# Dense FFN up-projections: one full-bank matmul over the stacked high and low activations, halves summed on the Vector engine

A Trainium2 kernel in raw Bass, reviewed for correctness before it was run.

## The reference

~~~python
import math
import jax, jax.numpy as jnp
from jax import lax
import numpy as np
D_MODEL = 1024
BATCH = 1
SEQ = 256
DEPTH = 2
CHUNK = 64
N_MIXERS = 2
N_A = (DEPTH + 1) // 2
N_B = DEPTH // 2
NORM_EPS = 1e-6
MLA_HEADS = 8
QK_NOPE = 128
QK_ROPE = 64
QK_HEAD = QK_NOPE + QK_ROPE
V_HEAD = 128
Q_LORA = 384
KV_LORA = 256
ROPE_BASE = 10000.0
Q_BLOCK = 128
LRU_WIDTH = D_MODEL
LRU_HEADS = 8
LRU_BLOCK = LRU_WIDTH // LRU_HEADS
CONV_WIDTH = 4
LRU_C = 8.0
DENSE_FF = 2816
N_EXPERTS = 8
TOP_K = 2
EXPERT_FF = 3584
MAX_POS_OFFSET = 8192
kernel_name = "hybrid_mla_rglru_moe_stream_encoder"
def rms_norm(x, g):
    x32 = x.astype(jnp.float32)
    y = x32 * lax.rsqrt(jnp.mean(x32 * x32, axis=-1, keepdims=True) + NORM_EPS)
    return (y * g.astype(jnp.float32)).astype(x.dtype)
def rope_tables(positions):
    inv = 1.0 / (ROPE_BASE ** (jnp.arange(0, QK_ROPE, 2, dtype=jnp.float32) / QK_ROPE))
    ang = positions.astype(jnp.float32)[..., None] * inv
    return jnp.cos(ang), jnp.sin(ang)
def apply_rope(x, cos, sin):
    x32 = x.astype(jnp.float32)
    half = QK_ROPE // 2
    x1, x2 = x32[..., :half], x32[..., half:]
    c = cos[:, :, None, :]
    s = sin[:, :, None, :]
    return jnp.concatenate([x1 * c - x2 * s, x1 * s + x2 * c], axis=-1).astype(x.dtype)
def chunk_causal_attention(q, k, v):
    b, s, h, dq = q.shape
    nb = s // Q_BLOCK
    scale = 1.0 / math.sqrt(dq)
    q_blocks = q.reshape(b, nb, Q_BLOCK, h, dq).transpose(1, 0, 2, 3, 4)
    key_chunk = jnp.arange(s) // CHUNK
    def one_block(args):
        qb, blk = args
        q_chunk = (blk * Q_BLOCK + jnp.arange(Q_BLOCK)) // CHUNK
        mask = key_chunk[None, :] <= q_chunk[:, None]
        sc = jnp.einsum('bqhd,bkhd->bhqk', qb, k, preferred_element_type=jnp.float32) * scale
        sc = jnp.where(mask[None, None], sc, -jnp.inf)
        p = jax.nn.softmax(sc, axis=-1)
        return jnp.einsum('bhqk,bkhd->bqhd', p.astype(v.dtype), v)
    out = lax.map(one_block, (q_blocks, jnp.arange(nb)))
    return out.transpose(1, 0, 2, 3, 4).reshape(b, s, h, v.shape[-1])
def mla_mixer(x, cos, sin, w_in, g_qa, w_qb, g_kva, w_kvb, g_qn, g_kn, w_o):
    b, s, _ = x.shape
    hcat = x @ w_in
    cq = hcat[..., :Q_LORA]
    ckv = hcat[..., Q_LORA:Q_LORA + KV_LORA]
    k_rope = hcat[..., Q_LORA + KV_LORA:]
    q = (rms_norm(cq, g_qa) @ w_qb).reshape(b, s, MLA_HEADS, QK_HEAD)
    kv = (rms_norm(ckv, g_kva) @ w_kvb).reshape(b, s, MLA_HEADS, QK_NOPE + V_HEAD)
    k_nope, v = kv[..., :QK_NOPE], kv[..., QK_NOPE:]
    k = jnp.concatenate(
        [k_nope, jnp.broadcast_to(k_rope[:, :, None, :], (b, s, MLA_HEADS, QK_ROPE))], axis=-1)
    q = rms_norm(q, g_qn)
    k = rms_norm(k, g_kn)
    q = jnp.concatenate([q[..., :QK_NOPE], apply_rope(q[..., QK_NOPE:], cos, sin)], axis=-1)
    k = jnp.concatenate([k[..., :QK_NOPE], apply_rope(k[..., QK_NOPE:], cos, sin)], axis=-1)
    o = chunk_causal_attention(q, k, v)
    return o.reshape(b, s, MLA_HEADS * V_HEAD) @ w_o
def rglru_mixer(x, w_in, b_in, conv_w, conv_b, w_gate_a, b_gate_a, w_gate_i, b_gate_i,
                lam, w_out, b_out):
    b, s, _ = x.shape
    hcat = x @ w_in + b_in
    gate_branch = jax.nn.gelu(hcat[..., :LRU_WIDTH], approximate=True)
    xb = hcat[..., LRU_WIDTH:]
    xp = jnp.pad(xb, ((0, 0), (CONV_WIDTH - 1, 0), (0, 0)))
    xc = conv_b + xp[:, 0:s] * conv_w[0]
    for j in range(1, CONV_WIDTH):
        xc = xc + xp[:, j:j + s] * conv_w[j]
    xh = xc.reshape(b, s, LRU_HEADS, LRU_BLOCK)
    r = jax.nn.sigmoid(jnp.einsum('bshi,hij->bshj', xh, w_gate_a) + b_gate_a).reshape(b, s, LRU_WIDTH)
    i = jax.nn.sigmoid(jnp.einsum('bshi,hij->bshj', xh, w_gate_i) + b_gate_i).reshape(b, s, LRU_WIDTH)
    log_a = LRU_C * r.astype(jnp.float32) * jax.nn.log_sigmoid(lam.astype(jnp.float32))
    a = jnp.exp(log_a)
    mult = jnp.sqrt(-jnp.expm1(2.0 * log_a))
    u = mult * (i * xc).astype(jnp.float32)
    def step(h_prev, inp):
        a_t, u_t = inp
        h_new = a_t * h_prev + u_t
        return h_new, h_new
    h0 = jnp.zeros((b, LRU_WIDTH), jnp.float32)
    _, hs = lax.scan(step, h0, (a.transpose(1, 0, 2), u.transpose(1, 0, 2)))
    y = hs.transpose(1, 0, 2).astype(x.dtype)
    return (y * gate_branch) @ w_out + b_out
def dense_swiglu(x, w1, w3, w2):
    return (jax.nn.silu(x @ w1) * (x @ w3)) @ w2
def moe_swiglu(x, w_router, b_router, w1, w3, w2):
    b, s, d = x.shape
    t = x.reshape(b * s, d)
    logits = jnp.dot(t, w_router, preferred_element_type=jnp.float32) + b_router.astype(jnp.float32)
    top_val, top_idx = lax.top_k(logits, TOP_K)
    top_w = jax.nn.softmax(top_val, axis=-1)
    gates = jnp.sum(jax.nn.one_hot(top_idx, N_EXPERTS, dtype=jnp.float32) * top_w[..., None], axis=1)
    out = jnp.zeros_like(t)
    for e in range(N_EXPERTS):
        he = jax.nn.silu(t @ w1[e]) * (t @ w3[e])
        out = out + gates[:, e:e + 1].astype(t.dtype) * (he @ w2[e])
    return out.reshape(b, s, d)
def _normal(k, shape, fan_in):
    return jax.random.normal(k, shape, jnp.float32) * (float(fan_in) ** -0.5)
def _gain(k, shape):
    return 1.0 + 0.02 * jax.random.normal(k, shape, jnp.float32)
def _bias(k, shape, scale=0.02):
    return scale * jax.random.normal(k, shape, jnp.float32)
def setup_inputs(seed: int = 0) -> dict:
    key = jax.random.key(seed)
    ks = jax.random.split(key, 40)
    d = D_MODEL
    x = jax.random.normal(ks[0], (BATCH, SEQ, d), jnp.float32)
    offset = jax.random.randint(ks[1], (BATCH, 1), 0, MAX_POS_OFFSET)
    positions = (jnp.arange(SEQ, dtype=jnp.int32)[None, :] + offset).astype(jnp.int32)
    norm_mix = _gain(ks[2], (DEPTH, d))
    norm_ffn = _gain(ks[3], (DEPTH, d))
    mla_w_in = _normal(ks[4], (N_A, d, Q_LORA + KV_LORA + QK_ROPE), d)
    mla_g_qa = _gain(ks[5], (N_A, Q_LORA))
    mla_w_qb = _normal(ks[6], (N_A, Q_LORA, MLA_HEADS * QK_HEAD), Q_LORA)
    mla_g_kva = _gain(ks[7], (N_A, KV_LORA))
    mla_w_kvb = _normal(ks[8], (N_A, KV_LORA, MLA_HEADS * (QK_NOPE + V_HEAD)), KV_LORA)
    mla_g_qn = _gain(ks[9], (N_A, QK_HEAD))
    mla_g_kn = _gain(ks[10], (N_A, QK_HEAD))
    mla_w_o = _normal(ks[11], (N_A, MLA_HEADS * V_HEAD, d), MLA_HEADS * V_HEAD)
    lru_w_in = _normal(ks[12], (N_B, d, 2 * LRU_WIDTH), d)
    lru_b_in = _bias(ks[13], (N_B, 2 * LRU_WIDTH))
    lru_conv_w = _normal(ks[14], (N_B, CONV_WIDTH, LRU_WIDTH), CONV_WIDTH)
    lru_conv_b = _bias(ks[15], (N_B, LRU_WIDTH))
    lru_w_gate_a = _normal(ks[16], (N_B, LRU_HEADS, LRU_BLOCK, LRU_BLOCK), LRU_BLOCK)
    lru_b_gate_a = _bias(ks[17], (N_B, LRU_HEADS, LRU_BLOCK))
    lru_w_gate_i = _normal(ks[18], (N_B, LRU_HEADS, LRU_BLOCK, LRU_BLOCK), LRU_BLOCK)
    lru_b_gate_i = _bias(ks[19], (N_B, LRU_HEADS, LRU_BLOCK))
    u = jax.random.uniform(ks[20], (N_B, LRU_WIDTH), jnp.float32, minval=0.9, maxval=0.999)
    sig = u ** (1.0 / LRU_C)
    lru_lambda = jnp.log(sig) - jnp.log1p(-sig)
    lru_w_out = _normal(ks[21], (N_B, LRU_WIDTH, d), LRU_WIDTH)
    lru_b_out = _bias(ks[22], (N_B, d))
    ffn_w1 = _normal(ks[23], (N_A, d, DENSE_FF), d)
    ffn_w3 = _normal(ks[24], (N_A, d, DENSE_FF), d)
    ffn_w2 = _normal(ks[25], (N_A, DENSE_FF, d), DENSE_FF)
    moe_w_router = _normal(ks[26], (N_B, d, N_EXPERTS), d)
    moe_b_router = _bias(ks[27], (N_B, N_EXPERTS), 0.01)
    moe_w1 = _normal(ks[28], (N_B, N_EXPERTS, d, EXPERT_FF), d)
    moe_w3 = _normal(ks[29], (N_B, N_EXPERTS, d, EXPERT_FF), d)
    moe_w2 = _normal(ks[30], (N_B, N_EXPERTS, EXPERT_FF, d), EXPERT_FF)
    return {
        "x": x, "positions": positions, "norm_mix": norm_mix, "norm_ffn": norm_ffn,
        "mla_w_in": mla_w_in, "mla_g_qa": mla_g_qa, "mla_w_qb": mla_w_qb,
        "mla_g_kva": mla_g_kva, "mla_w_kvb": mla_w_kvb, "mla_g_qn": mla_g_qn,
        "mla_g_kn": mla_g_kn, "mla_w_o": mla_w_o,
        "lru_w_in": lru_w_in, "lru_b_in": lru_b_in, "lru_conv_w": lru_conv_w,
        "lru_conv_b": lru_conv_b, "lru_w_gate_a": lru_w_gate_a, "lru_b_gate_a": lru_b_gate_a,
        "lru_w_gate_i": lru_w_gate_i, "lru_b_gate_i": lru_b_gate_i, "lru_lambda": lru_lambda,
        "lru_w_out": lru_w_out, "lru_b_out": lru_b_out,
        "ffn_w1": ffn_w1, "ffn_w3": ffn_w3, "ffn_w2": ffn_w2,
        "moe_w_router": moe_w_router, "moe_b_router": moe_b_router,
        "moe_w1": moe_w1, "moe_w3": moe_w3, "moe_w2": moe_w2,
    }
def reference(x, positions, norm_mix, norm_ffn,
              mla_w_in, mla_g_qa, mla_w_qb, mla_g_kva, mla_w_kvb, mla_g_qn, mla_g_kn, mla_w_o,
              lru_w_in, lru_b_in, lru_conv_w, lru_conv_b, lru_w_gate_a, lru_b_gate_a,
              lru_w_gate_i, lru_b_gate_i, lru_lambda, lru_w_out, lru_b_out,
              ffn_w1, ffn_w3, ffn_w2,
              moe_w_router, moe_b_router, moe_w1, moe_w3, moe_w2):
    cos, sin = rope_tables(positions)
    for i in range(DEPTH):
        j = i // N_MIXERS
        xn = rms_norm(x, norm_mix[i])
        if i % N_MIXERS == 0:
            x = x + mla_mixer(xn, cos, sin, mla_w_in[j], mla_g_qa[j], mla_w_qb[j], mla_g_kva[j],
                              mla_w_kvb[j], mla_g_qn[j], mla_g_kn[j], mla_w_o[j])
        else:
            x = x + rglru_mixer(xn, lru_w_in[j], lru_b_in[j], lru_conv_w[j], lru_conv_b[j],
                                lru_w_gate_a[j], lru_b_gate_a[j], lru_w_gate_i[j], lru_b_gate_i[j],
                                lru_lambda[j], lru_w_out[j], lru_b_out[j])
        xn = rms_norm(x, norm_ffn[i])
        if i % 2 == 0:
            x = x + dense_swiglu(xn, ffn_w1[j], ffn_w3[j], ffn_w2[j])
        else:
            x = x + moe_swiglu(xn, moe_w_router[j], moe_b_router[j], moe_w1[j], moe_w3[j], moe_w2[j])
    return x
_drawn_inputs = setup_inputs
def setup_inputs(seed=0):
    import zlib
    import numpy as np
    out = dict(_drawn_inputs(seed))
    spreads = {}
    factors = {'mla_g_qa': 4.572,
     'mla_g_qn': 3.667,
     'mla_g_kn': 4.612,
     'lru_b_gate_a': 31.0,
     'lru_b_gate_i': 19.208,
     'moe_b_router': 8.0}
    for name, (base, spread) in spreads.items():
        noise = np.random.default_rng([zlib.crc32(name.encode()), seed]).standard_normal(out[name].shape)
        drawn = base * np.exp(spread * noise) if base else spread * noise
        out[name] = __import__('jax').numpy.asarray(drawn.astype(out[name].dtype))
    for name, factor in factors.items():
        out[name] = (out[name] * factor).astype(out[name].dtype)
    return out
~~~

## The kernel before

This version passed the check below.

Parts that the change does not touch are left out, as marked.

~~~python
from contextlib import ExitStack
import numpy as np
import concourse.bass as bass
from concourse import mybir
ALU = mybir.AluOpType
ACT = mybir.ActivationFunctionType
AX = mybir.AxisListType
F32 = mybir.dt.float32
F32R = mybir.dt.float32r
I32 = mybir.dt.int32
U32 = mybir.dt.uint32
P = 128
BANK = 512
SBUF_BASE, SBUF_END = 16512, 229344
NORM_EPS = 1e-6
ROPE_BASE = 10000.0
UNIT = 2048
RAW_SLOTS = 14
ATT_SLOTS = 5
HI_SLOTS = 6
AHEAD = 5
MOE_AHEAD = 3
GROUP = 2
NEG = -1.0e30
MISS = 1000.0
TWO_PI_A = 6.28125
TWO_PI_B = round((2 * np.pi - TWO_PI_A) * 2 ** 21) / 2 ** 21
TWO_PI_C = float(2 * np.pi - TWO_PI_A - TWO_PI_B)
ROUND_MAGIC = 12582912.0
PI_FLOOR = 3.1415925
# ... lines 31 to 55 left out
def encoder_trunk(nc, x, positions, norm_mix, norm_ffn, mla_w_in, mla_g_qa, mla_w_qb, mla_g_kva,
# ... lines 57 to 60 left out
    _, SEQ, D = x.shape
    TT = SEQ // P
    KD = D // P
    Q_LORA, KV_LORA = mla_g_qa.shape[1], mla_g_kva.shape[1]
    QK_HEAD = mla_g_qn.shape[1]
    HEADS = mla_w_qb.shape[2] // QK_HEAD
    V_HEAD = mla_w_o.shape[1] // HEADS
    NOPE = mla_w_kvb.shape[2] // HEADS - V_HEAD
    ROPE = QK_HEAD - NOPE
    HALF = ROPE // 2
    CAT = mla_w_in.shape[2]
    LAT = (Q_LORA + KV_LORA) // P
    KQ, KKV = Q_LORA // P, KV_LORA // P
    FF = ffn_w1.shape[2]
    LRU_HEADS, E = lru_w_gate_a.shape[1], moe_w1.shape[1]
    EFF = moe_w1.shape[3]
# ... lines 77 to 84 left out
    U_WIN = [add((0, rows_of(w_in, 2 * i, 2))) for i in range(KD // 2)]
    U_KV = [add((0, rows_of(w_kvb, 0, KKV, slice(i * 1024, (i + 1) * 1024)))) for i in range(2)]
    U_Q = [add((0, rows_of(w_qb, 0, KQ, slice(i * BANK, (i + 1) * BANK)))) for i in range(3)]
    U_WO = [add((0, rows_of(w_o, 2 * i, 2))) for i in range(4)]
    N_ATT = len(units)
    FSTEPS = FF // 256
# ... lines 91 to 100 left out
    LSTEPS = LRU_HEADS // 2
    U_X = [add((0, rows_of(lru_w_in[0], 0, KD, slice(D + s * 256, D + (s + 1) * 256)))) for s in range(LSTEPS)]
    U_GA = add((0, lru_w_gate_a[0].rearrange("h i j -> i h j")),
               (LRU_HEADS * P, lru_w_gate_i[0].rearrange("h i j -> i h j")))
    U_G = [add((0, rows_of(lru_w_in[0], 0, KD, slice(s * 256, (s + 1) * 256)))) for s in range(LSTEPS)]
    U_O = [add((0, rows_of(lru_w_out[0], 2 * s, 2))) for s in range(LSTEPS)]
    N_PRE = len(units)
    width = [max(c + p.shape[1] * p.shape[2] for c, p in u) for u in units]
    CHUNK = 2 * BANK
    MCOLS = [(c, min(CHUNK, EFF - c)) for c in range(0, EFF, CHUNK)]
    MSTEPS = len(MCOLS)
    assert EFF % BANK == 0 and MCOLS[-1][1] == BANK and D == CHUNK and E % GROUP == 0
    OVERFLOWS = 2 * SEQ // (P + 1)
# ... lines 114 to 129 left out
    N_BODY = len(body_units)
    UPS = [KD // (UNIT // w) for c0, w in MCOLS]
    DOWNS = [w // (2 * P) for c0, w in MCOLS]
    TURN_AT = [M_W1[t + 1, 1 if UPS[t + 1] > 2 else 0] for t in range(MSTEPS - 1)] + [M_W2[MSTEPS - 2, 1]]
    assert N_BODY % RAW_SLOTS == 0 and N_BODY % MOE_AHEAD == 0 and AHEAD < HI_SLOTS
    OCC = N_BODY // RAW_SLOTS
    order = ([N_ATT % ATT_SLOTS] + list(range(ATT_SLOTS, RAW_SLOTS))
             + [(N_ATT + i) % ATT_SLOTS for i in range(1, ATT_SLOTS)])
    FAR_SLOTS = RAW_SLOTS - ATT_SLOTS
    KEPT = LSTEPS - 1
    def slot_of(g):
        if g < N_ATT:
            return g % ATT_SLOTS
        return order[(g - N_ATT if g < N_PRE else g - N_ATT + KEPT) % RAW_SLOTS]
    landed_at, count = [], [0] * RAW_SLOTS
    for g, parts in enumerate(units):
        count[slot_of(g)] += 16 * len(parts)
        landed_at.append(count[slot_of(g)])
    for g in range(N_PRE, N_PRE + MOE_AHEAD):
        landed_at.append(count[slot_of(g)] + 16)
        width.append(UNIT)
    slot_count = list(count)
    sbuf = Region(nc, SBUF_BASE, SBUF_END - SBUF_BASE)
    res = sbuf.take("residual", [P, TT, D])
    act_hi = sbuf.take("act_hi", [P, KD * SEQ], F32R)
    act_lo = sbuf.take("act_lo", [P, KD * SEQ], F32R)
    mid = sbuf.skip(18432)
    raw_region = sbuf.skip(RAW_SLOTS * UNIT * 4)
    hi_region = sbuf.skip(HI_SLOTS * UNIT * 4)
    w_hi = [Region(nc, hi_region.base + (i - N_PRE) % HI_SLOTS * UNIT * 4, UNIT * 4).take(f"w_hi{i}", [P, UNIT], F32R)
            for i in range(HI_SLOTS)]
    raw = [Region(nc, raw_region.base + i * UNIT * 4, UNIT * 4).take(f"w_raw{i}", [P, UNIT])
           for i in range(RAW_SLOTS)]
    w_lo = [Region(nc, raw_region.base + i * UNIT * 4, UNIT * 4).take(f"w_lo{i}", [P, UNIT], F32R)
            for i in range(RAW_SLOTS)]
    ident = sbuf.take("ident", [P, P])
    rows = sbuf.take("vector_rows", [P, P])
    lam = [sbuf.take(f"lam{i}", [P, LRU_HEADS]) for i in range(6)]
    cols = sbuf.take("vector_cols", [P, P])
    ones = sbuf.take("ones", [P, P])
    before = sbuf.take("before", [P, P])
    slot_ids = sbuf.take("slot_ids", [P, 2 * P])
    expert_ids = sbuf.take("expert_ids", [P, E])
    w_router = sbuf.take("w_router", [P, KD, E])
    b_router = sbuf.take("b_router", [P, E])
    sumsq = sbuf.take("sumsq", [P, 8])
    rstd = sbuf.take("rstd", [P, 8])
    minus_half = sbuf.take("minus_half", [P, 16])
    rank = sbuf.take("rank", [P, TT, E])
    gates = sbuf.take("gates", [P, TT, E])
    keys, keys_down, key_at = sbuf.take("keys", [P, E]), sbuf.take("keys_down", [P, E]), sbuf.take("key_at", [P, E], U32)
    top_keys = sbuf.take("top_keys", [P, E], I32)
    top_experts = sbuf.take("top_experts", [P, E], I32)
    slot_gate = sbuf.take("slot_gate", [P, 1])
    decay = sbuf.take("decay", [P, 2, LRU_HEADS])
    def over(base, size):
        return Region(nc, base, size)
    m = over(mid.base, 18432)
    trig = [m.take(f"trig{i}", [P, TT, HALF]) for i in range(4)]
    m = over(mid.base + 8192, 18432 - 8192)
    xn = m.take("x_normed", [P, TT, D])
    m = over(mid.base, 18432)
    kr = m.take("k_rope", [P, TT, HEADS, ROPE])
    qr = m.take("q_rope", [P, TT, HEADS, ROPE])
    rope_t = [m.take(f"rope_t{i}", [P, TT, HEADS, HALF]) for i in range(4)]
    junk = over(mid.base + 8192, 8192).take("squares", [P, UNIT])
    m = over(mid.base, 18432)
    f_h = [m.take(f"ffn_h{i}", [P, BANK]) for i in range(2)]
    f_hi = m.take("ffn_h_hi", [P, BANK], F32R)
    f_lo = m.take("ffn_h_lo", [P, BANK], F32R)
    m = over(mid.base, 18432)
    xpad = m.take("xb_padded", [P, 2, SEQ + 4])
    lc_hi = m.take("lru_hi", [P, 2, SEQ], F32R)
    lc_lo = m.take("lru_lo", [P, 2, SEQ], F32R)
    homes = [m.at] + [raw_region.base + slot_of(N_PRE - RAW_SLOTS + s) * UNIT * 4 for s in range(KEPT)]
    xc, ra, iu, tm, ly_hi, ly_lo = [], [], [], [], [], []
    for s, home in enumerate(homes):
        m = over(home, UNIT * 4)
        for bufs, name in ((xc, "xb_conv"), (ra, "r_then_a"), (iu, "i_then_y"), (tm, "t_then_mult")):
            bufs.append(m.take(f"{name}{s}", [P, 2, SEQ]))
        ly_hi.append(over(home + 2048, 2048).take(f"lru_y_hi{s}", [P, 2, SEQ], F32R))
        ly_lo.append(over(home + 6144, 2048).take(f"lru_y_lo{s}", [P, 2, SEQ], F32R))
    a_squared = gate = xc
    m = over(mid.base, 18432)
    rx = m.take("router_x", [P, TT, D])
    rxT = m.take("router_xT", [P, KD, SEQ])
    rsm = [m.take(f"router_small{i}", [P, TT, 8]) for i in range(10)]
    ridx = m.take("router_idx", [P, TT, 8], U32)
    m = over(mid.base, 18432)
    selT = m.take("select_T", [P, SEQ], F32R)
    e_h = m.take("expert_h", [P, CHUNK])
    hT_hi = m.take("expert_hT_hi", [P, CHUNK], F32R)
    hT_lo = m.take("expert_hT_lo", [P, CHUNK], F32R)
    m = over(hi_region.base + MOE_AHEAD * UNIT * 4, (HI_SLOTS - MOE_AHEAD) * UNIT * 4)
    in_hi = m.take("expert_in_hi", [P, KD, GROUP * P], F32R)
    in_lo = m.take("expert_in_lo", [P, KD, GROUP * P], F32R)
# ... lines 226 to 262 left out
    R_MIX, R_FFN, R_QA, R_KVA, R_QN, R_KN, R_BIN, R_CW, R_CB, R_BA, R_BI, R_LAM, R_BO, R_GR = (
# ... lines 264 to 278 left out
    with ctx:
        ps = ctx.enter_context(nc.psum_tensor("ps", [P, 8, BANK], F32))
        def sem(name):
            return ctx.enter_context(nc.semaphore(name))
# ... lines 283 to 300 left out
        cat_ready = sem("cat_ready")
        cat_sq = sem("cat_sq")
        lat_rstd, lat_turned = sem("lat_rstd"), sem("lat_turned")
        lat_hi_ready, lat_lo_ready = sem("lat_hi_ready"), sem("lat_lo_ready")
        kv0_copied, kv1_copied, q_copied = sem("kv0_copied"), sem("kv1_copied"), sem("q_copied")
        kn0_scaled = sem("kn0_scaled")
        head_sq, head_sq_act, head_rstd = sem("head_sq"), sem("head_sq_act"), sem("head_rstd")
        kq_normed, kq_turned = sem("kq_normed"), sem("kq_turned")
        kqT_act, kqT_dve = sem("kqT_act"), sem("kqT_dve")
        scores_ready, smax_ready, exp_ready = sem("scores_ready"), sem("smax_ready"), sem("exp_ready")
        probs_ready, probs_turned, probsT_ready = (
            sem("probs_ready"), sem("probs_turned"), sem("probsT_ready"))
        pv_ready, o_hi_ready, o_lo_ready = sem("pv_ready"), sem("o_hi_ready"), sem("o_lo_ready")
        f_silu, f_h_ready, f_hi_ready, f_lo_ready = (
            sem("f_silu"), sem("f_h_ready"), sem("f_hi_ready"), sem("f_lo_ready"))
        gates_done = sem("gates_done")
        xb_ready, conv_ready, xc_hi_ready, xc_lo_ready = (
            sem("xb_ready"), sem("conv_ready"), sem("xc_hi_ready"), sem("xc_lo_ready"))
        gate_ready, sig_ready, at_ready, v_ready, mult_ready = (
            sem("gate_ready"), sem("sig_ready"), sem("at_ready"), sem("v_ready"), sem("mult_ready"))
        y_ready, y_hi_ready, y_lo_ready = sem("y_ready"), sem("y_hi_ready"), sem("y_lo_ready")
        lam_exp, lam_ready = sem("lam_exp"), sem("lam_ready")
        w_gained = sem("w_gained")
        gain_rows, rx_ready, rx_turned, rxT_ready = (
            sem("gain_rows"), sem("rx_ready"), sem("rx_turned"), sem("rxT_ready"))
        tok_hi_ready, tok_lo_ready = sem("tok_hi_ready"), sem("tok_lo_ready")
        logits_ready, top_ready, top_exp, mask_ready, ranks_ready, routed = (
            sem("logits_ready"), sem("top_ready"), sem("top_exp"), sem("mask_ready"),
            sem("ranks_ready"), sem("routed"))
        sel_ready, gathered, selT_turned = sem("sel_ready"), sem("gathered"), sem("selT_turned")
        in_hi_ready, in_lo_ready = sem("in_hi_ready"), sem("in_lo_ready")
# ... lines 332 to 339 left out
        R_PRE = 3 * 2 * TT
# ... lines 341 to 360 left out
        TURNS = sum(w // BANK for _, w in MCOLS)
        IN_BANKS = KD * GROUP * P // BANK
# ... lines 363 to 375 left out
        def _(sp):
# ... lines 377 to 379 left out
            for g, parts in enumerate(units):
                if g <= N_ATT:
                    if g >= ATT_SLOTS:
                        sp.wait_ge(unit_used, g - ATT_SLOTS + 1)
                elif g <= N_ATT + FAR_SLOTS:
                    sp.wait_ge(pv_ready, HEADS)
                else:
                    sp.wait_ge(unit_used, g - RAW_SLOTS + 1)
                for c0, src in parts:
                    n, w = src.shape[1], src.shape[2]
                    dst = raw[slot_of(g)][:, c0:c0 + n * w].rearrange("p (k n) -> p k n", k=n)
                    sp.dma_start(dst, src).then_inc(raw_landed[slot_of(g)], 16)
            def one_pass(base, d, e):
                one = slice(e, e + 1) if isinstance(e, int) else bass.ds(e, 1)
                w1, w3, w2 = (w[0, one] for w in (moe_w1, moe_w3, moe_w2))
                for u, (name, k0, n, c0, w) in enumerate(body_units):
# ... lines 396 to 398 left out
                    if isinstance(base, int) and base + d * N_BODY + u < RAW_SLOTS:
                        sp.wait_ge(unit_used, min(N_PRE + u - RAW_SLOTS + KEPT + 1, N_PRE))
                    else:
                        sp.wait_ge(unit_used, base + (d * N_BODY + N_PRE + u - RAW_SLOTS + 1))
                    sp.dma_start(dst, src.rearrange("o (k p) n -> p (o k) n", p=P)).then_inc(raw_landed[slot], 16)
            def body(n, e, off):
                base = held(sp, n * N_BODY)
# ... lines 406 to 417 left out
        def _(pool):
            own = Chain(pool, pool_own)
            def power(dst, src, n, scale, bias, done):
                own.link(pool.tensor_scalar(dst, src, scale, bias, ALU.mult, ALU.add))
                pool.tensor_tensor(dst, dst, minus_half[:, 0:n], ALU.pow).then_inc(done, 1)
            def norm(i):
                pool.wait_ge(sq_act, i + 1)
# ... lines 425 to 478 left out
        def _(pe):
            def product(dst, a, b, start, stop):
                pe.matmul(dst, a[0], b[0], start=start, stop=False)
                pe.matmul(dst, a[0], b[1], start=False, stop=False)
# ... lines 483 to 486 left out
            def token_block(k, i):
                return tuple(t[:, k * SEQ + i * P:k * SEQ + (i + 1) * P] for t in acts)
            def tokens(k):
                return tuple(t[:, k * SEQ:(k + 1) * SEQ] for t in acts)
            def cols_of(g, c0, n):
                return tuple(t[:, c0:c0 + n] for t in split_ap(g))
            def use(g):
# ... lines 494 to 512 left out
            for j, g in enumerate(U_WIN):
                use(g)
                for kk in range(2):
                    k = 2 * j + kk
                    pe.wait_ge(act_lo_ready, k + 1)
                    for i in range(TT):
                        for c in range(2):
                            w = CAT // 2
                            ins = product(ps[:, 2 * i + c, 0:w], token_block(k, i),
                                          cols_of(g, kk * CAT + c * w, w), k == 0, k == KD - 1)
                ins.then_inc(unit_used, 1)
            pe.wait_ge(vec_landed, 16 * (len(vectors) + 1))
            pe.transpose(ps[:, 7, 0:P], rows[:], ident[:])
# ... lines 526 to 534 left out
            for j, g in enumerate(U_KV):
# ... lines 536 to 538 left out
                for i in range(TT):
                    for c in range(2):
                        for k in range(KKV):
                            ins = product(ps[:, 4 * j + 2 * i + c, :],
                                          parts(lat, slice(None), KQ + k, slice(i * P, (i + 1) * P)),
                                          cols_of(g, k * 1024 + c * BANK, BANK), k == 0, k == KKV - 1)
                ins.then_inc(unit_used, 1)
            for j, g in enumerate(U_Q):
                use(g)
                for i in range(TT):
                    pe.wait_ge(kv1_copied if j == 1 else kv0_copied, 2 * i + (6 if j == 2 else 2))
                    for k in range(KQ):
                        ins = product(ps[:, 2 * j + i, :],
                                      parts(lat, slice(None), k, slice(i * P, (i + 1) * P)),
                                      cols_of(g, k * BANK, BANK), k == 0, k == KQ - 1)
                ins.then_inc(unit_used, 1)
            pe.wait_ge(kv0_copied, 8)
            pe.wait_ge(kv1_copied, 8)
            pe.wait_ge(q_copied, 6)
            for b in range(12):
# ... lines 559 to 562 left out
                elif b >= 8:
                    pe.wait_ge(kq_normed, 3 if b < 10 else 5)
                    pe.wait_ge(kqT_act, b // 2 - 3)
                    pe.wait_ge(kqT_dve, b // 2 - 3)
# ... lines 567 to 602 left out
            def values(h):
# ... lines 604 to 608 left out
                pe.matmul(ps[:, 6 + h % 2, P:SEQ], vt[:, 1, h, :], prT[h % 2][:, SEQ:3 * P],
                          start=False, stop=True).then_inc(pv_ready, 1)
            for h in range(HEADS + 3):
                if h < HEADS:
# ... lines 613 to 617 left out
            def into_residual(g, chunk_parts, first, last):
                use(g)
                if last:
                    for i in range(TT):
                        for c in range(2):
                            for kk in range(2):
                                ins = product(ps[:, 2 * i + c, :], chunk_parts(kk, i),
                                              cols_of(g, kk * D + c * BANK, BANK), first and kk == 0, kk == 1)
                            ins.then_inc(unit_used if (i, c) == (TT - 1, 1) else sum_ready, 1)
                    return
                for kk in range(2):
                    for i in range(TT):
                        a = chunk_parts(kk, i)
                        for c in range(2):
                            ins = product(ps[:, 2 * i + c, :], a, cols_of(g, kk * D + c * BANK, BANK),
                                          first and kk == 0, False)
                ins.then_inc(unit_used, 1)
            for j, g in enumerate(U_WO):
                pe.wait_ge(o_lo_ready, 2 * j + 2)
                into_residual(g, lambda kk, i: token_block(2 * j + kk, i), j == 0, j == 3)
            turn_norm(1)
            def ffn_up(g, s, which):
                use(g)
                for c in range(2):
                    for k in range(KD):
                        if s == 0 and which == 0 and c == 0:
                            pe.wait_ge(act_lo_ready, KD + k + 1)
                        ins = product(ps[:, 4 + 2 * (s % 2) + which, c * SEQ:(c + 1) * SEQ],
                                      cols_of(g, k * 256 + c * P, P), tokens(k), k == 0, k == KD - 1)
                ins.then_inc(unit_used, 1)
            def ffn_down(s):
                pe.wait_ge(f_lo_ready, s + 1)
                if s == 0:
                    pe.wait_ge(res_ready, 4)
                into_residual(U_F2[s], lambda kk, i: (f_hi[:, kk * SEQ + i * P:kk * SEQ + (i + 1) * P],
                                                      f_lo[:, kk * SEQ + i * P:kk * SEQ + (i + 1) * P]),
                              s == 0, s == FSTEPS - 1)
            for s in range(FSTEPS + 1):
                if s < FSTEPS:
                    if s == 0:
                        pe.wait_ge(act_lo_ready, KD + 2)
                    if s >= 2:
                        pe.wait_ge(f_h_ready, s - 1)
                    ffn_up(U_F1[s], s, 0)
                if s:
                    ffn_down(s - 1)
                if s < FSTEPS:
                    ffn_up(U_F3[s], s, 1)
            turn_norm(2)
            def lru_in(g, bank, counted=True):
                use(g)
                for c in range(2):
                    for k in range(KD):
                        if g == U_X[0] and c == 0:
                            pe.wait_ge(act_lo_ready, 2 * KD + k + 1)
                        ins = product(ps[:, bank, c * SEQ:(c + 1) * SEQ],
                                      cols_of(g, k * 256 + c * P, P), tokens(k), k == 0, k == KD - 1)
                if counted:
                    ins.then_inc(unit_used, 1)
            def lru_out(s):
                pe.wait_ge(y_lo_ready, s + 1)
                into_residual(U_O[s], lambda kk, i: (ly_hi[s][:, kk, i * P:(i + 1) * P], ly_lo[s][:, kk, i * P:(i + 1) * P]),
                              False, s == LSTEPS - 1)
            def lru_gates(s, done, count):
                if s == 0:
# ... lines 683 to 685 left out
                for a in range(2):
                    for c in range(2):
                        ins = product(ps[:, 6 + a, c * SEQ:(c + 1) * SEQ],
                                      cols_of(U_GA, (a * LRU_HEADS + 2 * s + c) * P, P),
                                      (lc_hi[:, c, :], lc_lo[:, c, :]), True, True)
                ins.then_inc(done, count)
# ... lines 692 to 762 left out
            def scatter(base, number):
                pe.wait_ge(selT_ready, number)
                for i in range(TT):
                    for b in range(2):
# ... lines 767 to 769 left out
                        pe.matmul(ps[:, 2 + 2 * i + b, :], selT[:, i * P:(i + 1) * P], y_lo[b][:],
                                  start=False, stop=True).then_inc(scattered, 1)
            def one_pass(bases, d, e, kind):
                u_base, t_base, v_base, h_base, s_base, n, g_base, gs_base = bases
# ... lines 774 to 793 left out
                def up(table, t, first_bank):
                    c0, w = MCOLS[t]
                    for j in range(UPS[t]):
                        u = table[t, j]
                        split(u)
                        if t == 0 and table is M_W1 and j < 2:
                            pe.wait_ge(in_lo_ready, g_base + (2 if j == 0 else IN_BANKS))
                        name, k0, nk, _, _ = body_units[u]
                        for k in range(nk):
                            kk = k0 + k
                            a = (in_hi[:, kk, col:col + P], in_lo[:, kk, col:col + P])
                            for b in range(w // BANK):
                                ins = product(ps[:, first_bank + b, :], a, cols_of(N_PRE + u, k * w + b * BANK, BANK),
                                              kk == 0, kk == KD - 1)
                        ins.then_inc(unit_used, 1)
                        if u == M_W1[0, 1]:
                            if kind != "extra":
# ... lines 811 to 815 left out
                def down(t):
                    for j in range(DOWNS[t]):
# ... lines 818 to 820 left out
                        for k in range(2):
                            c = 2 * j + k
                            for b in range(2):
                                ins = product(ps[:, 4 + b, :], (hT_hi[:, c * P:(c + 1) * P], hT_lo[:, c * P:(c + 1) * P]),
                                              cols_of(N_PRE + u, k * D + b * BANK, BANK),
                                              t == 0 and c == 0, t == MSTEPS - 1 and c == 3)
                        ins.then_inc(unit_used, 1)
                        if u == TURN_AT[MSTEPS - 1]:
                            turn(MSTEPS - 1)
# ... lines 830 to 859 left out
        def _(act):
            split = [0]
            def hi(g):
# ... lines 863 to 865 left out
                if g >= HI_SLOTS:
                    act.wait_ge(unit_used, g - HI_SLOTS + 1)
                act.activation(w_hi[hi_slot(g)][:, 0:width[g]], raw[slot_of(g)][:, 0:width[g]],
                               ACT.Copy).then_inc(hi_ready, 1)
# ... lines 870 to 886 left out
            for g in range(6):
                hi(g)
            act.wait_ge(unit_used, U_WIN[-1] + 1)
            for i in range(TT):
                act.wait_ge(rstd_ready, 1)
# ... lines 892 to 911 left out
            def copy_kv(j):
                act.wait_ge(unit_used, U_KV[j] + 1)
                for c in range(2):
                    src = ps[:, 4 * j + c, :].rearrange("p (h d) -> p h d", h=2)
# ... lines 916 to 918 left out
                    act.activation(vt[:, 0, h:h + 2, :], src[:, :, NOPE:], ACT.Copy,
                                   scale=rstd[:, 4:5]).then_inc(kv0_copied, 1)
            def head_squares(which, src, width, squares):
                for h in range(HEADS):
                    act.activation(squares[:, h * width:(h + 1) * width], src[:, 0, h, :], ACT.Square,
                                   accum_out=ssh[:, which, h:h + 1]).then_inc(head_sq_act, 1)
            act.wait_ge(lat_rstd, 1)
            copy_kv(0)
# ... lines 927 to 931 left out
            for j in range(3):
                hi(9 + j)
                act.wait_ge(unit_used, U_Q[j] + 1)
                for i in range(TT):
                    q_flat = qn[:, i, :, :].rearrange("p h d -> p (h d)")
# ... lines 937 to 974 left out
            def head_hi(h):
                act.wait_ge(pv_ready, h + 1)
                act.activation(act_hi[:, h * SEQ:(h + 1) * SEQ], ps[:, 6 + h % 2, 0:SEQ],
                               ACT.Copy).then_inc(o_hi_ready, 1)
            for h in range(HEADS + 3):
                if h < HEADS:
                    exps(h)
                if 2 <= h < HEADS + 2:
                    probs_T(h - 2)
                if h >= 3:
                    head_hi(h - 3)
            for g in range(12, 17):
                hi(g)
            norm_squares(1)
            norm_apply(1)
            hi(17)
            norm_hi(1, R_FFN)
            def f_gate(s):
                b = 4 + 2 * (s % 2)
                act.wait_ge(unit_used, U_F1[s] + 1)
                act.activation(f_h[s % 2][:], ps[:, b, :], ACT.Silu).then_inc(f_silu, 1)
            def f_split(s):
                act.wait_ge(f_h_ready, s + 1)
                act.activation(f_hi[:], f_h[s % 2][:], ACT.Copy).then_inc(f_hi_ready, 1)
            hi(N_ATT + AHEAD)
            f_gate(0)
            hi(N_ATT + AHEAD + 1)
            f_split(0)
            act.wait_ge(lam_ready, 1)
            act.activation(lam[1][:], lam[0][:], ACT.Exp).then_inc(lam_exp, 1)
            for s in range(1, FSTEPS):
                hi(U_F1[s] + AHEAD)
                f_gate(s)
                hi(U_F1[s] + AHEAD + 1)
                f_split(s)
                hi(U_F1[s] + AHEAD + 2)
            norm_squares(2)
            norm_apply(2)
            norm_hi(2, R_MIX + KD)
            def x_work(s):
                act.wait_ge(unit_used, U_X[s] + 1)
                if s:
                    act.wait_ge(conv_ready, 2 * s)
# ... lines 1018 to 1024 left out
            def sigmoids(s):
                if s < LSTEPS - 1:
                    act.wait_ge(gates_done, s + 1)
                else:
                    act.wait_ge(unit_used, U_G[0] + 1)
                for a, dst in enumerate((ra[s], iu[s])):
                    for c in range(2):
# ... lines 1032 to 1045 left out
            def gelu(s):
                act.wait_ge(unit_used, U_G[s] + 1)
                for c in range(2):
                    b = R_BIN + 2 * s + c
# ... lines 1050 to 1096 left out
            for i in range(TT):
                act.wait_ge(rx_ready, 2 * (i + 1))
                act.activation(act_hi[:, i * D:(i + 1) * D], rx[:, i, :], ACT.Copy).then_inc(tok_hi_ready, 1)
            act.wait_ge(top_ready, 1)
            act.activation(rsm[3][:, :, 0:1], rsm[2][:, :, 0:1], ACT.Exp).then_inc(top_exp, 1)
# ... lines 1102 to 1108 left out
            def one_pass(bases, d, l_base, kind):
                u_base, t_base, v_base, h_base, s_base, n, g_base, gs_base = bases
                u0, t0, v0, h0 = d * N_BODY + N_PRE, d * MSTEPS, d * TURNS, d * 2
                def hi_of(u):
                    slot = slot_of(N_PRE + u)
                    landed = slot_count[slot] + 16 * (d * OCC + u // RAW_SLOTS + 1)
                    act.wait_ge(raw_landed[slot], l_base + landed)
                    act.wait_ge(unit_used, u_base + (u0 + u - MOE_AHEAD + 1))
                    act.activation(w_hi[hi_slot(N_PRE + u)][:], raw[slot][:], ACT.Copy).then_inc(hi_ready, 1)
                def silu(t):
                    w = MCOLS[t][1]
                    act.wait_ge(unit_used, u_base + (u0 + M_W1[t, UPS[t] - 1] + 1))
                    act.activation(e_h[:, 0:w], ps[:, 0:w // BANK, :].rearrange("p b n -> p (b n)"),
                                   ACT.Silu).then_inc(silu_ready, 1)
                def turned(t):
                    for b in range(MCOLS[t][1] // BANK):
# ... lines 1125 to 1146 left out
                if kind in ("mid", "next"):
                    for u in range(MOE_AHEAD - 1):
                        hi_of(N_BODY + u)
                act.wait_ge(unit_used, u_base + (u0 + N_BODY))
                act.wait_ge(gate_col_ready, n + (d + 1))
                for b in range(2):
# ... lines 1153 to 1167 left out
        def _(dve):
# ... lines 1169 to 1236 left out
            def rope(x1, x2, o1, o2, shape, done=None):
# ... lines 1238 to 1243 left out
                for ins in (dve.tensor_tensor(o1, t[0], t[1], ALU.subtract),
                            dve.tensor_tensor(o2, t[2], t[3], ALU.add)):
                    ins.then_inc(done, 1) if done else own.step(ins)
                own.settle()
            kshape = [P, TT, 1, HALF]
# ... lines 1249 to 1253 left out
            def copy_kv(j):
                dve.wait_ge(unit_used, U_KV[j] + 1)
                for c in range(2):
                    src = ps[:, 4 * j + 2 + c, :].rearrange("p (h d) -> p h d", h=2)
# ... lines 1258 to 1326 left out
            def head_lo(h):
                dve.wait_ge(o_hi_ready, h + 1)
                at = slice(h * SEQ, (h + 1) * SEQ)
                dve.tensor_tensor(act_lo[:, at], ps[:, 6 + h % 2, 0:SEQ], act_hi[:, at].bitcast(F32),
                                  ALU.subtract).then_inc(o_lo_ready, 1)
            dve.wait_ge(head_rstd, 2)
# ... lines 1333 to 1339 left out
            def add_residual(last_unit, n):
                for i in range(TT):
                    for c in range(2):
                        if (i, c) == (TT - 1, 1):
                            dve.wait_ge(unit_used, last_unit + 1)
                        else:
                            dve.wait_ge(sum_ready, 3 * n + 2 * i + c + 1)
                        at = slice(c * BANK, (c + 1) * BANK)
                        dve.tensor_tensor(res[:, i, at], res[:, i, at], ps[:, 2 * i + c, :], ALU.add).then_inc(res_ready, 1)
            for g in range(12, 17):
                lo(g)
            add_residual(U_WO[-1], 0)
            norm_scale(1)
            norm_apply(1)
            norm_lo(1, R_FFN)
            lo(17)
            def f_mult(s):
                b = 4 + 2 * (s % 2)
                h = f_h[s % 2][:]
                dve.wait_ge(unit_used, U_F3[s] + 1)
                dve.wait_ge(f_silu, s + 1)
                dve.tensor_tensor(h, h, ps[:, b + 1, :], ALU.mult).then_inc(f_h_ready, 1)
                dve.wait_ge(f_hi_ready, s + 1)
                dve.tensor_tensor(f_lo[:], f_h[s % 2][:], f_hi[:].bitcast(F32), ALU.subtract).then_inc(f_lo_ready, 1)
            lo(N_ATT + AHEAD)
            f_mult(0)
            lo(N_ATT + AHEAD + 1)
            dve.wait_ge(small_landed, 32)
            for k in range(KD):
                r = R_FFN + KD + k
                dve.tensor_scalar(w_router[:, k, :], w_router[:, k, :], cols[:, r:r + 1], None,
                                  ALU.mult).then_inc(w_gained, 1)
            absl, z, d, w, w2, acc = lam
            lam_cols = cols[:, R_LAM:R_LAM + LRU_HEADS]
            own.link(dve.tensor_scalar(d[:], lam_cols, -1.0, None, ALU.mult))
            dve.tensor_tensor(absl[:], lam_cols, d[:], ALU.min).then_inc(lam_ready, 1)
            dve.wait_ge(lam_exp, 1)
            own.link(dve.tensor_scalar(d[:], z[:], 2.0, None, ALU.add))
            own.link(dve.reciprocal(d[:], d[:]))
            own.link(dve.tensor_tensor(w[:], z[:], d[:], ALU.mult))
            own.link(dve.tensor_tensor(w2[:], w[:], w[:], ALU.mult))
            own.link(dve.memset(acc[:], 2.0 / 19))
            for k in range(17, 0, -2):
                own.link(dve.tensor_tensor(acc[:], acc[:], w2[:], ALU.mult))
                own.link(dve.tensor_scalar(acc[:], acc[:], 2.0 / k, None, ALU.add))
            own.link(dve.tensor_tensor(acc[:], acc[:], w[:], ALU.mult))
            own.link(dve.tensor_scalar(d[:], cols[:, R_LAM:R_LAM + LRU_HEADS], 0.0, None, ALU.min))
            own.link(dve.tensor_tensor(d[:], d[:], acc[:], ALU.subtract))
            own.step(dve.tensor_scalar(decay[:, 0, :], d[:], -8.0, None, ALU.mult))
            own.link(dve.tensor_scalar(decay[:, 1, :], d[:], 8.0, None, ALU.mult))
            for s in range(1, FSTEPS):
                lo(U_F1[s] + AHEAD)
                lo(U_F1[s] + AHEAD + 1)
                f_mult(s)
                if s < FSTEPS - 1:
                    lo(U_F1[s] + AHEAD + 2)
            add_residual(U_F2[FSTEPS - 1], 1)
            norm_scale(2)
            norm_apply(2)
            norm_lo(2, R_MIX + KD)
            lo(U_F1[FSTEPS - 1] + AHEAD + 2)
            own.link(dve.memset(xpad[:, :, 0:3], 0.0))
            def conv(s):
                dve.wait_ge(xb_ready, 2 * (s + 1))
                for c in range(2):
                    h = 2 * s + c
                    def tap(j):
                        return cols[:, R_CW + j * KD + h:R_CW + j * KD + h + 1]
                    own.step(dve.tensor_scalar(xc[s][:, c, :], xpad[:, c, 0:SEQ], tap(0), cols[:, R_CB + h:R_CB + h + 1],
                                               ALU.mult, ALU.add))
                own.settle()
                for j in range(1, 4):
                    for c in range(2):
                        h = 2 * s + c
                        w_j = cols[:, R_CW + j * KD + h:R_CW + j * KD + h + 1]
                        ins = dve.scalar_tensor_tensor(out=xc[s][:, c, :], in0=xpad[:, c, j:j + SEQ], scalar=w_j,
                                                       in1=xc[s][:, c, :], op0=ALU.mult, op1=ALU.add)
                        ins.then_inc(conv_ready, 1) if j == 3 else own.step(ins)
                    own.settle()
            def conv_lo(s):
# ... lines 1420 to 1545 left out
            def one_pass(bases, d, e, off, kind):
# ... lines 1547 to 1553 left out
                def mult(t):
                    w = MCOLS[t][1]
                    dve.wait_ge(unit_used, u_base + (u0 + M_W3[t, UPS[t] - 1] + 1))
                    dve.wait_ge(silu_ready, t_base + (t0 + t + 1))
                    dve.tensor_tensor(e_h[:, 0:w], e_h[:, 0:w], ps[:, 2:2 + w // BANK, :].rearrange("p b n -> p (b n)"),
# ... lines 1559 to 1622 left out
_INS = ["x", "positions", "norm_mix", "norm_ffn", "mla_w_in", "mla_g_qa", "mla_w_qb", "mla_g_kva", "mla_w_kvb",
# ... lines 1624 to 1626 left out
def kernel(**inputs):
# ... lines 1628 to 1636 left out
    args = [nc.dram_tensor(name, a.shape, _mybir.dt.from_np(a.dtype), kind="ExternalInput").ap()
            for name, a in arrays.items()]
    shape = inputs["x"].shape
    args.append(nc.dram_tensor("out_dram", shape, _mybir.dt.float32, kind="ExternalOutput").ap())
# ... lines 1641 to 1643 left out
~~~

## The change

Each up-projection used three split-precision matmuls of 256 columns per contraction step. The new form streams the high and low activations together as one 512-column moving operand against the high weights. It then adds the low-weight term into the first half of the bank with a second, 256-column matmul. A Vector-engine reduction folds the two halves into SBUF, so Silu and the gate multiply read SBUF rather than PSUM. The gate and up products take fixed bank pairs 4–5 and 6–7, handed back to the TensorEngine through two new semaphores.

~~~diff
--- before.py
+++ after.py
@@ -152,8 +152,9 @@
     sbuf = Region(nc, SBUF_BASE, SBUF_END - SBUF_BASE)
     res = sbuf.take("residual", [P, TT, D])
     act_hi = sbuf.take("act_hi", [P, KD * SEQ], F32R)
     act_lo = sbuf.take("act_lo", [P, KD * SEQ], F32R)
+    act_both = Region(nc, sbuf.at - 2 * KD * SEQ * 4, 2 * KD * SEQ * 4).take("act_both", [P, 2, KD * SEQ], F32R)
     mid = sbuf.skip(18432)
     raw_region = sbuf.skip(RAW_SLOTS * UNIT * 4)
     hi_region = sbuf.skip(HI_SLOTS * UNIT * 4)
     w_hi = [Region(nc, hi_region.base + (i - N_PRE) % HI_SLOTS * UNIT * 4, UNIT * 4).take(f"w_hi{i}", [P, UNIT], F32R)
@@ -196,8 +197,9 @@
     m = over(mid.base, 18432)
     f_h = [m.take(f"ffn_h{i}", [P, BANK]) for i in range(2)]
     f_hi = m.take("ffn_h_hi", [P, BANK], F32R)
     f_lo = m.take("ffn_h_lo", [P, BANK], F32R)
+    f_b = over(mid.base + 16384, 2048).take("ffn_up", [P, BANK])
     m = over(mid.base, 18432)
     xpad = m.take("xb_padded", [P, 2, SEQ + 4])
     lc_hi = m.take("lru_hi", [P, 2, SEQ], F32R)
     lc_lo = m.take("lru_lo", [P, 2, SEQ], F32R)
@@ -312,8 +314,9 @@
             sem("probs_ready"), sem("probs_turned"), sem("probsT_ready"))
         pv_ready, o_hi_ready, o_lo_ready = sem("pv_ready"), sem("o_hi_ready"), sem("o_lo_ready")
         f_silu, f_h_ready, f_hi_ready, f_lo_ready = (
             sem("f_silu"), sem("f_h_ready"), sem("f_hi_ready"), sem("f_lo_ready"))
+        f_a_summed, f_b_summed = sem("f_a_summed"), sem("f_b_summed")
         gates_done = sem("gates_done")
         xb_ready, conv_ready, xc_hi_ready, xc_lo_ready = (
             sem("xb_ready"), sem("conv_ready"), sem("xc_hi_ready"), sem("xc_lo_ready"))
         gate_ready, sig_ready, at_ready, v_ready, mult_ready = (
@@ -638,13 +641,17 @@
             turn_norm(1)
             def ffn_up(g, s, which):
                 use(g)
                 for c in range(2):
+                    bank = 4 + 2 * which + c
                     for k in range(KD):
                         if s == 0 and which == 0 and c == 0:
                             pe.wait_ge(act_lo_ready, KD + k + 1)
-                        ins = product(ps[:, 4 + 2 * (s % 2) + which, c * SEQ:(c + 1) * SEQ],
-                                      cols_of(g, k * 256 + c * P, P), tokens(k), k == 0, k == KD - 1)
+                        w = cols_of(g, k * 256 + c * P, P)
+                        pe.matmul(ps[:, bank, :].rearrange("p (j t) -> p j t", j=2), w[0],
+                                  act_both[:, :, k * SEQ:(k + 1) * SEQ], start=k == 0, stop=k == KD - 1)
+                        ins = pe.matmul(ps[:, bank, 0:SEQ], w[1], act_hi[:, k * SEQ:(k + 1) * SEQ],
+                                        start=False, stop=k == KD - 1)
                 ins.then_inc(unit_used, 1)
             def ffn_down(s):
                 pe.wait_ge(f_lo_ready, s + 1)
                 if s == 0:
@@ -655,14 +662,16 @@
             for s in range(FSTEPS + 1):
                 if s < FSTEPS:
                     if s == 0:
                         pe.wait_ge(act_lo_ready, KD + 2)
-                    if s >= 2:
-                        pe.wait_ge(f_h_ready, s - 1)
+                    else:
+                        pe.wait_ge(f_a_summed, s)
                     ffn_up(U_F1[s], s, 0)
                 if s:
                     ffn_down(s - 1)
                 if s < FSTEPS:
+                    if s:
+                        pe.wait_ge(f_b_summed, s)
                     ffn_up(U_F3[s], s, 1)
             turn_norm(2)
             def lru_in(g, bank, counted=True):
                 use(g)
@@ -989,11 +998,10 @@
             norm_apply(1)
             hi(17)
             norm_hi(1, R_FFN)
             def f_gate(s):
-                b = 4 + 2 * (s % 2)
-                act.wait_ge(unit_used, U_F1[s] + 1)
-                act.activation(f_h[s % 2][:], ps[:, b, :], ACT.Silu).then_inc(f_silu, 1)
+                act.wait_ge(f_a_summed, s + 1)
+                act.activation(f_h[s % 2][:], f_h[s % 2][:], ACT.Silu).then_inc(f_silu, 1)
             def f_split(s):
                 act.wait_ge(f_h_ready, s + 1)
                 act.activation(f_hi[:], f_h[s % 2][:], ACT.Copy).then_inc(f_hi_ready, 1)
             hi(N_ATT + AHEAD)
@@ -1352,17 +1360,25 @@
             norm_scale(1)
             norm_apply(1)
             norm_lo(1, R_FFN)
             lo(17)
+            def fold(dst, bank):
+                both = ps[:, bank:bank + 2, :].rearrange("p c (j t) -> p c t j", j=2)
+                return dve.tensor_reduce(dst[:].rearrange("p (c t) -> p c t", c=2), both, AX.X, ALU.add)
+            def sum_a(s):
+                dve.wait_ge(unit_used, U_F1[s] + 1)
+                fold(f_h[s % 2], 4).then_inc(f_a_summed, 1)
             def f_mult(s):
-                b = 4 + 2 * (s % 2)
                 h = f_h[s % 2][:]
                 dve.wait_ge(unit_used, U_F3[s] + 1)
+                fold(f_b, 6).then_inc(f_b_summed, 1)
+                dve.wait_ge(f_b_summed, s + 1)
                 dve.wait_ge(f_silu, s + 1)
-                dve.tensor_tensor(h, h, ps[:, b + 1, :], ALU.mult).then_inc(f_h_ready, 1)
+                dve.tensor_tensor(h, h, f_b[:], ALU.mult).then_inc(f_h_ready, 1)
                 dve.wait_ge(f_hi_ready, s + 1)
                 dve.tensor_tensor(f_lo[:], f_h[s % 2][:], f_hi[:].bitcast(F32), ALU.subtract).then_inc(f_lo_ready, 1)
             lo(N_ATT + AHEAD)
+            sum_a(0)
             f_mult(0)
             lo(N_ATT + AHEAD + 1)
             dve.wait_ge(small_landed, 32)
             for k in range(KD):
@@ -1388,8 +1404,9 @@
             own.step(dve.tensor_scalar(decay[:, 0, :], d[:], -8.0, None, ALU.mult))
             own.link(dve.tensor_scalar(decay[:, 1, :], d[:], 8.0, None, ALU.mult))
             for s in range(1, FSTEPS):
                 lo(U_F1[s] + AHEAD)
+                sum_a(s)
                 lo(U_F1[s] + AHEAD + 1)
                 f_mult(s)
                 if s < FSTEPS - 1:
                     lo(U_F1[s] + AHEAD + 2)
~~~

## The check

The check is the build for the chip, then a run in the instruction-level simulator with its race detector on. The run must end, and the outputs must be finite and agree with the reference within bounds. The ways it can end:

A. it passes
B. a data race: two accesses to the same memory (SBUF, PSUM or DRAM) that nothing orders, a PSUM bank conflict among them
C. a semaphore race: a wait that different increments can meet, or an increment or clear that is not ordered with a wait and can change what the wait sees
D. deadlock or hang: instructions wait on each other for ever, whether the build finds the cycle, the simulator stops, or the run times out
E. NaN or inf turns up in an output or on the way
F. wrong values: finite, but they differ from the reference by more than the check allows
G. a read of memory that was never written or still holds another tile's data, or an access out of bounds
H. the build refuses the kernel: no space, an operand or instruction that the hardware rules do not allow, or a check of the builder such as low-precision accumulation
I. the chip stops the program with an error

## The review, before the run

**Arithmetic.** The old `product` gave w_hi·hi, w_hi·lo and w_lo·hi. The new first matmul puts w_hi·hi in columns 0–255 and w_hi·lo in 256–511. The second adds w_lo·hi to 0–255. The fold view `"p c (j t) -> p c t j"` has shape [128, 2, 256, 2], and reducing X gives [128, 2, 256]. That matches `"p (c t) -> p c t"`, the old column order. Everything folded is fp32.

**Written bits.** At k=0 the start matmul covers all 512 columns of its bank, so every bit is set before the half-bank matmul adds. The two values of `c` now sit in separate banks, so neither start clears the other. At k=7 the wide matmul carries stop and a start=False matmul follows it. The Trainium skill's PSUM page says the stop flag has no effect on the hardware. Only a stricter group check in the simulator could object.

**Aliased operand.** `act_both` starts at `sbuf.at - 2 * KD * SEQ * 4`, which is 16384 bytes back. `act_hi` and `act_lo` are 8192 bytes each and were taken in succession, so j=0 is high and j=1 is low. The bytes are written through the other two handles as F32R. The visible kernel already overlays regions such as `w_lo` on `raw`, but shows no tensor that is read only through an alias. Ordering is unchanged: `act_lo_ready, KD + k + 1` covers both halves of block k.

**Banks 4–5.** PE writes them and DVE reads them in `sum_a`. F1 of trip s waits `f_a_summed >= s`, which is the count after `sum_a(s-1)`.

**Banks 6–7.** F3 of trip s waits `f_b_summed >= s`, the count after the fold in `f_mult(s-1)`. `ffn_down` uses banks 0–3. ACT no longer touches PSUM in this loop.

**First trip.** Bank 4 keeps its old `KD + 2` wait. Bank 5 (c=1) follows the c=0 loop, which has waited through KD+8, so the normalisation transposes have been consumed. Banks 6–7 come later still. The last folds precede the final `f_lo_ready`, hence the last `ffn_down` and `turn_norm(2)`.

**`f_h[s % 2]`.** `sum_a(s)` overwrites it. The ACT read in `f_split(s-2)` is closed by DVE's earlier `f_hi_ready` wait. DVE's own last read raises `f_lo_ready`, passes through `ffn_down(s-2)` on PE, and returns through `unit_used` for F1[s]. In-place Silu waits `f_a_summed, s + 1`, and the multiply waits `f_silu, s + 1`.

**`f_b`.** It occupies mid+16384 to mid+18432. The FFN buffers end at 8192 and `xn` fills 8192–16384. The LRU home ends at 6176+8192=14368. The router scratch that reaches past 16384 comes much later. Same-engine read after write is closed by `dve.wait_ge(f_b_summed, s + 1)`. The next overwrite follows the `f_h_ready` to `f_hi_ready` round trip.

**Deadlock.** FSTEPS is 11. DVE runs `lo(F1+5)`, `sum_a`, `lo(F1+6)`, `f_mult`. ACT runs `hi(F1+5)`, `f_gate`, `hi(F1+6)`, `f_split`.
- `hi(F1+5)` needs only units before F1[s], so `sum_a(s)` can run and release `f_gate(s)`.
- `hi(F1+6)` needs F1[s], which is already used.
- F3[s] needs the fold of trip s-1, which precedes the `f_lo_ready` that `ffn_down(s-1)` already required.
- F1[s+1] needs only `sum_a(s)`.

At s=0 neither new PE wait applies. Each new semaphore has one producer and reaches 11; the highest waits are 11 on ACT for `f_a_summed`, 11 on DVE for `f_b_summed`, and 10 on PE for both.

**Build.** The moving operand is [128, 2, 256], or 512 columns, and the output is exactly one bank. The reduction has three free dimensions and one PSUM input, and its output is fp32. The positional order `AX.X, ALU.add` cannot be confirmed from the visible lines.

**Least trust.** The `act_both` alias together with the accumulate after stop. Both are sound by address and by written bits, and only an extra tool check would refuse them.

Chances: A 83%, B 4%, C 1%, D 2%, E 1%, F 2%, G 2%, H 4%, I 1%.

Forecast: A.

## The result

The version read memory that it had not written, or went out of bounds.

~~~text
RuntimeError: Attempt to read data for sbuf tensor act_both_52 (id: 9) accessed memory that's potentially conflicting with
  - act_hi_50 (line 36, 
~~~

## The repair

A later version passed the same check. Against the failing version:

~~~diff
--- before.py
+++ after.py
@@ -145,21 +145,20 @@
     for g, parts in enumerate(units):
         count[slot_of(g)] += 16 * len(parts)
         landed_at.append(count[slot_of(g)])
     for g in range(N_PRE, N_PRE + MOE_AHEAD):
         landed_at.append(count[slot_of(g)] + 16)
         width.append(UNIT)
     slot_count = list(count)
     sbuf = Region(nc, SBUF_BASE, SBUF_END - SBUF_BASE)
     res = sbuf.take("residual", [P, TT, D])
-    act_hi = sbuf.take("act_hi", [P, KD * SEQ], F32R)
-    act_lo = sbuf.take("act_lo", [P, KD * SEQ], F32R)
-    act_both = Region(nc, sbuf.at - 2 * KD * SEQ * 4, 2 * KD * SEQ * 4).take("act_both", [P, 2, KD * SEQ], F32R)
+    act_both = sbuf.take("act_both", [P, 2, KD * SEQ], F32R)
+    act_hi, act_lo = act_both[:, 0, :], act_both[:, 1, :]
     mid = sbuf.skip(18432)
     raw_region = sbuf.skip(RAW_SLOTS * UNIT * 4)
     hi_region = sbuf.skip(HI_SLOTS * UNIT * 4)
     w_hi = [Region(nc, hi_region.base + (i - N_PRE) % HI_SLOTS * UNIT * 4, UNIT * 4).take(f"w_hi{i}", [P, UNIT], F32R)
             for i in range(HI_SLOTS)]
     raw = [Region(nc, raw_region.base + i * UNIT * 4, UNIT * 4).take(f"w_raw{i}", [P, UNIT])
            for i in range(RAW_SLOTS)]
     w_lo = [Region(nc, raw_region.base + i * UNIT * 4, UNIT * 4).take(f"w_lo{i}", [P, UNIT], F32R)
             for i in range(RAW_SLOTS)]
@@ -641,22 +640,26 @@
             turn_norm(1)
             def ffn_up(g, s, which):
                 use(g)
                 for c in range(2):
                     bank = 4 + 2 * which + c
                     for k in range(KD):
                         if s == 0 and which == 0 and c == 0:
                             pe.wait_ge(act_lo_ready, KD + k + 1)
                         w = cols_of(g, k * 256 + c * P, P)
-                        pe.matmul(ps[:, bank, :].rearrange("p (j t) -> p j t", j=2), w[0],
-                                  act_both[:, :, k * SEQ:(k + 1) * SEQ], start=k == 0, stop=k == KD - 1)
-                        ins = pe.matmul(ps[:, bank, 0:SEQ], w[1], act_hi[:, k * SEQ:(k + 1) * SEQ],
-                                        start=False, stop=k == KD - 1)
+                        def whole():
+                            return pe.matmul(ps[:, bank, :].rearrange("p (j t) -> p j t", j=2), w[0],
+                                             act_both[:, :, k * SEQ:(k + 1) * SEQ], start=k == 0, stop=k == KD - 1)
+                        if k == 0:
+                            whole()
+                        pe.matmul(ps[:, bank, 0:SEQ], w[1], act_hi[:, k * SEQ:(k + 1) * SEQ], start=False, stop=False)
+                        if k:
+                            ins = whole()
                 ins.then_inc(unit_used, 1)
             def ffn_down(s):
                 pe.wait_ge(f_lo_ready, s + 1)
                 if s == 0:
                     pe.wait_ge(res_ready, 4)
                 into_residual(U_F2[s], lambda kk, i: (f_hi[:, kk * SEQ + i * P:kk * SEQ + (i + 1) * P],
                                                       f_lo[:, kk * SEQ + i * P:kk * SEQ + (i + 1) * P]),
                               s == 0, s == FSTEPS - 1)
             for s in range(FSTEPS + 1):
~~~

## Which parts matter

Each of these was run through the same check:

- only the part of the repair at lines 650 to 653 (from `pe.matmul(ps[:, bank, :].rearrange("p (j t) -> p j t", j=2), w[0],`) of the failing version: read memory that it had not written, or went out of bounds, as before

## Why

**The fault.** The change gave one stretch of SBUF a third name:

`act_both = Region(nc, sbuf.at - 2 * KD * SEQ * 4, 2 * KD * SEQ * 4).take("act_both", [P, 2, KD * SEQ], F32R)`

With KD = 8 and SEQ = 256 it starts 16384 bytes per partition behind the allocation point. `act_hi` and `act_lo`, taken just before it, hold 8192 bytes each. So `act_both` lies over both of them, while the simulator knows three separate tensors.

In the lines shown, the bytes are written only as `act_hi` and `act_lo`. Examples are `act.activation(act_hi[:, h * SEQ:(h + 1) * SEQ], ...` and `dve.tensor_tensor(act_lo[:, at], ...`. The new name is used once after its declaration, as the moving operand `act_both[:, :, k * SEQ:(k + 1) * SEQ]` in `ffn_up`. No printed line writes through it.

**How the message comes about.** In code order, the first read through `act_both` is the matmul at s = 0, which = 0, c = 0, k = 0. It follows `pe.wait_ge(act_lo_ready, KD + k + 1)`. Activation data is in place by then: the version before read `act_hi` and `act_lo` behind the same wait and passed. But the high half of those bytes is on record as `act_hi`'s, and `act_both` has no write of its own. The simulator refuses: "Attempt to read data for sbuf tensor act_both_52 (id: 9) accessed memory that's potentially conflicting with - act_hi_50". The message does not name the instruction; the only reader of `act_both` in the code is this matmul.

The kernel's other overlays do not excuse this one. `f_hi`, for instance, shares the `mid` area with other tensors. But `f_split` writes it under its own name before `f_mult` and `ffn_down` read it.

**The repair.** These two lines take the aliased tensor away:

`act_both = sbuf.take("act_both", [P, 2, KD * SEQ], F32R)`
`act_hi, act_lo = act_both[:, 0, :], act_both[:, 1, :]`

There is now one tensor and two views of it. Every write through `act_hi` or `act_lo` is a write to `act_both`, and the wide read finds bytes that belong to its own tensor. By the arithmetic above, the addresses, the values and the semaphore order stay the same. This hunk corrects what the simulator is told about ownership, and no data movement changes.

The second hunk reorders the matmuls. For k ≥ 1 the half-bank product goes first, so the wide matmul with `stop=k == KD - 1` ends the group. In the failing version a `start=False` matmul followed a wide one that already carried stop. Run on its own, this hunk failed as before, so it does not cure the reported fault.

**Not settled.** The declaration lines without the reorder were not run. So the evidence does not say whether the reorder was also needed, that is, whether the simulator would have refused a matmul after stop. The message is cut inside its first entry, so it is not shown whether `act_lo` was listed too. Line 36, which it cites, is among the lines left out, as is the body of `Region`.

## On a chip

Probably only the checker objects. The Trainium skill's SBUF page describes an engine operand as one start address with step and count pairs, so the tensor's name never reaches the instruction; by the code's arithmetic the matmul would read the bytes that `act_hi` and `act_lo` wrote, behind the same wait as before. Nothing shown ran on a chip.

## The review in hindsight

The review named the right place, "The `act_both` alias together with the accumulate after stop", and then forecast A with 2% on G.

It had the deciding fact in hand: "The bytes are written through the other two handles as F32R." It also noted that the kernel "shows no tensor that is read only through an alias". "Ordering is unchanged" was right. What went wrong was the weight given to the closing remark, "Both are sound by address and by written bits, and only an extra tool check would refuse them." Such a refusal was treated as unlikely, although the run is in the simulator, and its record of which tensor owns the bytes counts towards the result.

A search of the printed code for `act_both` shows the pattern. The name occurs in its declaration and in one matmul operand, and never as a destination. The comparison with `w_lo` over `raw` drew a distinction that the forecast did not use: an overlay that is written under its own name before it is read, as `f_hi` is, differs from one that is only read.

The arithmetic of the alias address and the semaphore order were worked out correctly. The doubt about the matmul after stop remains open, since no run isolates it.

## What to carry to other kernels

When a change lays a second tensor over live memory, list the writes and the reads made under each name. A tensor that was read but never written under its own name was refused here, although by the code's arithmetic the addresses, the values and the semaphore order were right. To see two neighbouring buffers as one operand, allocate the whole as one tensor and make the parts views of it, as the passing version does.
